# Two-layer trunk: differential attention, forget-gate attention, normalisation and gated feed-forward

A Trainium2 kernel in Tile, and a series of changes to it. Each change is traced through the code, then its result is given.

Layer 0 runs differential attention and layer 1 forget-gate attention over eight head pairs, and each layer ends in a normalised output projection and a gated feed-forward block computed as seven block products per half-split matrix. Most matmul operands are split into a high and a low F32R part, so that in `mm3` three products stand for one F32 product. `tick` and `tock` advance the scores, the softmax and the `Values` objects of a pair, while a generator in `fill` issues projection work between them. The down projection is a list of steps with loads, makes, products and drains hung on step numbers. Pools with a fixed number of slots per tag hold all tiles, and the data dependencies between engines are turned into semaphores automatically.

## The inputs

The reference program's inputs, by name, type and shape:

~~~text
x: float32 [1, 1024, 1024]
positions: int32 [1, 1024]
diff_w_qkv: float32 [1, 1024, 3072]
diff_lambda_q1: float32 [1, 64]
diff_lambda_k1: float32 [1, 64]
diff_lambda_q2: float32 [1, 64]
diff_lambda_k2: float32 [1, 64]
diff_subln_g: float32 [1, 128]
diff_w_o: float32 [1, 1024, 1024]
fox_w_in: float32 [1, 1024, 3088]
fox_b_f: float32 [1, 16]
fox_w_o: float32 [1, 1024, 1024]
mla_w_down: float32 [0, 1024, 672]
mla_q_norm_g: float32 [0, 384]
mla_kv_norm_g: float32 [0, 256]
mla_w_uq: float32 [0, 384, 1536]
mla_w_ukv: float32 [0, 256, 2048]
mla_w_o: float32 [0, 1024, 1024]
moba_w_qkv: float32 [0, 1024, 3072]
moba_w_o: float32 [0, 1024, 1024]
ffn_w_in: float32 [2, 1024, 5632]
ffn_conv_w: float32 [2, 3, 2816]
ffn_conv_b: float32 [2, 2816]
ffn_w_out: float32 [2, 2816, 1024]
ln1_g: float32 [2, 1024]
ln1_b: float32 [2, 1024]
ln2_g: float32 [2, 1024]
ln2_b: float32 [2, 1024]
~~~

## The kernel

This version passes the check below. Parts that the changes do not touch are left out, as marked.

~~~python
import math
from contextlib import ExitStack
from functools import partial
import numpy as np
import concourse.bass as bass
from concourse import mybir
F32 = mybir.dt.float32
F32R = mybir.dt.float32r
BF16 = mybir.dt.bfloat16
I32 = mybir.dt.int32
AF = mybir.ActivationFunctionType
ALU = mybir.AluOpType
AX = mybir.AxisListType
PSUM = bass.MemoryType.PSUM
DRAM = bass.MemoryType.DRAM
P = 128
S = 1024
D = 1024
KT = D // P
NP = 8
FF = 2816
NF = FF // P
DH = 64
ALPHA = math.sqrt(2.0)
LN_EPS = 1e-5
RMS_EPS = 1e-6
LAM_INIT = 0.2
BIG = 3.0e38
ROPE_THETA = 500000.0
AHEAD = 6
EARLY = 8
D_EV, D_ROT, D_CUT, D_TV = 1, 9, 14, 1
LAG, VLAG, W_C = 1, 0, 2
FL = 1
TR = ((0, 1), (2, 3, 4), (5, 6, 7), ())
PIN = 1
D_MV = 2
WARM, EARLY0 = 11, 4
D_RD = 4
PSF, PSN, PN17 = (0,), 3, 0
PN1, PN2, PN3 = 256, 0, 256
PF = (0, 0, 0, 0)
S2, S3 = 1, 0
M7, G4 = 15, 8
ORDER = (0, 2, 1, 3)
T_ST, N_R, N_A = 2, 4, 6
X0_A, X0_B, X1 = 1, 2.5, 12
W_V, FRAC = 1, 0
POOL_SUMS = (1, 2, 5, 6, 7)
class Trunk:
    def __init__(self, ctx, tc, ins, out):
        self.tc, self.nc = tc, tc.nc
        self.i, self.out = ins, out
        pool = lambda **k: ctx.enter_context(tc.tile_pool(**k))
        self.cp = pool(name="const", bufs=1)
        self.xp = pool(name="act", bufs=16)
        self.wp = pool(name="wgt", bufs=3)
        self.qp = pool(name="qkv", bufs=7)
        self.tp = pool(name="tmp", bufs=4)
        self.pp = pool(name="prob", bufs=5)
        self.tt = pool(name="probT", bufs=3)
        self.lp = pool(name="bcast", bufs=2)
        self.sp = pool(name="small", bufs=8)
        self.ps = pool(name="psS", bufs=2, space=PSUM)
        self.pm = pool(name="psM", bufs=4, space=PSUM)
        self.dr = pool(name="scr", bufs=1, space=DRAM)
        self.nid = 0
    def nm(self, s):
        self.nid += 1
        return f"{s}_{self.nid}"
    def small(self, w=1, tag="sm", bufs=8):
        return self.sp.tile([P, w], F32, tag=f"{tag}{w}", name=self.nm(tag), bufs=bufs)
    def tmp(self, dt=F32, pool=None, tag="t", **k):
        return (pool or self.tp).tile([P, 1024], dt, tag=tag, name=self.nm(tag), **k)
    def split(self, hi, lo, src, scale=None):
        nc = self.nc
        nc.scalar.activation(hi, src, AF.Copy, scale=1.0 if scale is None else scale)
        if scale is None:
            nc.vector.tensor_tensor(lo, src, hi.bitcast(F32), op=ALU.subtract)
        else:
            nc.vector.scalar_tensor_tensor(
                lo, src, scale, hi.bitcast(F32), op0=ALU.mult, op1=ALU.subtract)
    def mm3(self, out, wh, wl, xh, xl, start, stop, onto=False):
        mm = partial(self.nc.tensor.matmul, skip_group_check=onto)
        mm(out, wh, xh, start=start, stop=False)
        mm(out, wh, xl, start=False, stop=False)
        mm(out, wl, xh, start=False, stop=stop)
    def weight(self, src):
        return self.cut(self.fetch(src))
    def fetch(self, src):
        st = self.wp.tile([P, 1024], F32, tag="wst", name=self.nm("wst"), bufs=2)
        self.nc.sync.dma_start(st, src)
        return st
    def cut(self, st, alt=None):
        if alt:
            wh, wl = alt
        else:
            wh = self.wp.tile([P, 1024], F32R, tag="wh", name=self.nm("wh"))
            wl = self.wp.tile([P, 1024], F32R, tag="wl", name=self.nm("wl"))
        self.split(wh, wl, st)
        return wh, wl
    def consts(self):
        nc, cp, i = self.nc, self.cp, self.i
        self.ident = cp.tile([P, P], F32, name="ident")
        nc.sync.dma_start(self.ident, i["ident"])
        mask = self.spare()[:, :P]
        nc.sync.dma_start(mask, i["mask"])
        self.mask = cp.tile([P, 1024], BF16, name="mask")
        nc.gpsimd.memset(self.mask[:, :1024 - P], 0.0)
        nc.vector.tensor_scalar(self.mask[:, 1024 - P:], mask, -1.0, None, op0=ALU.mult)
        self.qz = [[cp.tile([P, P], F32R, name=f"qz{h}{b}") for b in range(2)] for h in range(2)]
        for h in range(2):
            for t in self.qz[h]:
                nc.gpsimd.memset(t[64 - 64 * h:128 - 64 * h, :].bitcast(F32), 0.0)
        self.nz = [0, 0]
        self.ones = cp.tile([P, P], F32, name="ones")
        nc.vector.memset(self.ones, 1.0)
        self.cw, self.cb = [], []
        for l in range(2):
            cw = cp.tile([P, NF, 3], F32, name=f"cw{l}")
            cb = cp.tile([P, NF], F32, name=f"cb{l}")
            nc.sync.dma_start(cw, i["cw"][l])
            nc.sync.dma_start(cb, i["cb"][l])
            self.cw.append(cw)
            self.cb.append(cb)
        self.eps_rms = cp.tile([P, 1], F32, name="eps_rms")
        nc.vector.memset(self.eps_rms, RMS_EPS)
        self.eps_ln = cp.tile([P, 1], F32, name="eps_ln")
        nc.vector.memset(self.eps_ln, LN_EPS)
        self.gsub = cp.tile([P, 1], F32, name="gsub")
        nc.sync.dma_start(self.gsub, i["subln"])
        nc.vector.tensor_scalar(self.gsub, self.gsub, (1.0 - LAM_INIT) * -0.5 / P, None, op0=ALU.mult)
    def lam(self):
# ... lines 134 to 136 left out
        d = self.cp.tile([P, 2], F32, name="lamd")
# ... lines 138 to 141 left out
        self.nlam = self.cp.tile([P, 1], F32, name="nlam")
        nc.vector.tensor_tensor(self.nlam, d[:, 1:2], d[:, 0:1], op=ALU.subtract)
        nc.vector.tensor_scalar(self.nlam, self.nlam, -LAM_INIT, None, op0=ALU.add)
    def spare(self, dt=F32):
        return self.qp.tile([P, 1024], dt, tag="q1", name=self.nm("sp"))
    def rope_angles(self):
        nc, q = self.nc, self.nc.gpsimd
        rot = self.rot = self.cp.tile([P, 2], F32, name="rot")
# ... lines 150 to 175 left out
    def rope_tables(self):
# ... lines 177 to 181 left out
        tab = self.lp.tile([P, 1024], F32, tag="lg", name="rope")
        turns = tab.rearrange("p (k s j) -> p s k j", s=2, j=P)
        self.cos, self.sin = turns[:, 0], turns[:, 1]
        dr = self.dr.tile([64, 1024], F32, name="rope")
# ... lines 186 to 193 left out
    def exp_table(self):
        nc = self.nc
        with self.tc.tile_critical():
            nc.scalar.preload_act_table_set("natural_log_exp_and_others")
            for t in self.angles[2:]:
                nc.scalar.copy(t[:, :1], t[:, :1])
    def xtile(self, which):
        return self.xp.tile([P, 512], F32R, tag=which, name=self.nm(which))
    def load_x(self, c, kts=range(0, KT, 2)):
        for kt in kts:
            st = self.tmp(pool=self.pp, tag="p")
# ... lines 205 to 211 left out
    def dense_steps(self, ps, wh, wl, c, m=P):
        for kt in range(KT):
            self.mm3(ps, wh[:, kt * m:kt * m + m], wl[:, kt * m:kt * m + m],
                     self.xh[kt, c], self.xl[kt, c], kt == 0, kt == KT - 1)
            yield
    def dense(self, *a):
        for _ in self.dense_steps(*a):
            pass
    def mbank(self):
        return self.pm.tile([P, 512], F32, tag="m", name=self.nm("m"))
    def sbank(self):
        return self.ps.tile([P, 1024], F32, tag="s", name=self.nm("s"))
    def qtile(self, par):
        return self.qp.tile([P, 1024], F32R, tag=f"q{par}", name=self.nm("q"))
    def split_q(self, par, src, lo, scale, sl):
        x, y = par
        self.split(x[:, sl], lo, src, scale)
        return x[:, sl], y[:, sl], lo
    def move_q(self, x, y, lo, l):
        dma = lambda d, s: self.nc.sync.dma_start(d.bitcast(F32), s.bitcast(F32))
        if l == 0:
# ... lines 233 to 239 left out
    def split_k(self, par, src, sl):
        a, b, lo = [t[:, sl] for t in par[:3]]
        self.split(a, lo, src)
        return (a, b, lo, par[3][:, sl] if len(par) > 3 else None)
    def move_k(self, a, b, lo, lo1):
        dma = lambda d, s: self.nc.sync.dma_start(d.bitcast(F32), s.bitcast(F32))
        dma(b[0:64], a[64:128])
        dma(b[64:128], a[64:128])
        dma(a[64:128], a[0:64])
        if lo1 is not None:
            dma(lo1[0:64], lo[64:128])
    def after(self, n, fn, *args):
        self.queue.append([n, partial(fn, *args)])
    def later(self, fn, *args):
        if self.fill is None:
            fn(*args)
        else:
            self.after(D_MV, fn, *args)
    def step(self):
        next(self.fill, None)
        self.pulse()
    def pulse(self):
        for e in self.queue:
            e[0] -= 1
        due = [e for e in self.queue if e[0] <= 0]
        self.queue = [e for e in self.queue if e[0] > 0]
        for e in due:
            e[1]()
    def ahead(self, i):
        if i < len(self.slabs):
            self.stage[i] = self.fetch(self.slabs[i])
    def ready(self, i):
        if i < len(self.slabs):
            self.w[i] = self.cut(self.stage.pop(i))
    def first_loads(self, pos):
        nc = self.nc
        st = [self.wp.tile([P, 1024], F32, tag="wst", name=self.nm("wst"), bufs=2) for _ in range(2)]
        for s in range(2):
            self.w[s] = [self.wp.tile([P, 1024], F32R, tag=t, name=self.nm(t)) for t in ("wh", "wl")]
# ... lines 279 to 289 left out
    def warm(self):
        nc = self.nc
        w = self.spare(BF16)[:, :512]
        nc.vector.memset(w, 0.0)
        ps = self.mbank()
        for _ in range(WARM):
            nc.tensor.matmul(ps, w[:, :P], w, start=True, stop=True)
# ... lines 297 to 379 left out
    def result(self, l, s, c, ps, dst, t):
        sl = slice(c * 512, c * 512 + 512)
        if dst is not None:
            self.nc.scalar.activation(dst[:, sl], ps, AF.Copy, scale=-DH ** -0.5 if s == 0 else 1.0)
        elif s == 0:
            lo = self.tp.tile([P, 512], F32R, tag="sq", name=self.nm("ql"), bufs=1)
            self.later(self.move_q, *self.split_q(t[:2], ps, lo, -DH ** -0.5, sl), l)
        else:
            self.later(self.move_k, *self.split_k((*t[2:5], t[7]), ps, sl))
    def halves(self, dst, t, c):
        sl = slice(c * 512, c * 512 + 512)
        q, k = dst[0][:, sl], dst[1][:, sl]
        self.later(self.move_q, *self.split_q(t[:2], q, q.bitcast(F32R), None, sl), 0)
        self.later(self.move_k, *self.split_k(t[2:5], k, sl))
# ... lines 394 to 405 left out
    def turn(self, dst, r, c):
        nc = self.nc
        t = r["t"][:, c * 512:c * 512 + 512]
        r1, r2 = [x.rearrange("p (k j) -> p k j", j=P) for x in (t[:, :256], t[:, 256:])]
        cs = slice(2 * c, 2 * c + 2)
        nc.vector.tensor_tensor(r2, r2, self.sin[:, cs], op=ALU.mult)
        nc.vector.tensor_tensor(r1, r1, self.cos[:, cs], op=ALU.mult)
        nc.vector.tensor_tensor(r2, r2, r1, op=ALU.add)
        for j, x in enumerate(dst[:2]):
            for h in range(2):
                rows = 64 * j + 32 * h
                nc.sync.dma_start(x[48:80, c * 512 + h * 256:c * 512 + h * 256 + 256], t[rows:rows + 32, 256:])
    def turn_v(self, l, g, vf, va, vb, wait=False):
        tb = self.mbank()
        for j in range(4):
            self.nc.tensor.transpose(tb[:, j * P:j * P + P],
                                     vf[:, (4 * g + j) * P:(4 * g + j + 1) * P], self.ident)
        if wait:
            self.after(D_TV, self.cut_v, l, g, tb, va, vb)
        else:
            self.cut_v(l, g, tb, va, vb)
    def cut_v(self, l, g, tb, va, vb):
        if l == 0:
            self.split(va[:, g * 512:g * 512 + 512], vb[:, g * 512:g * 512 + 512], tb)
        else:
            t3 = tb.rearrange("p (k d) -> p k d", k=4)
            v3 = [t.rearrange("p (k d) -> p k d", k=8)[:, 4 * g:4 * g + 4] for t in (va, vb)]
            for h in range(2):
                self.split(v3[h][:, :, 64 * h:64 * h + 64],
                           v3[h][:, :, 64 - 64 * h:128 - 64 * h], t3[:, :, 64 * h:64 * h + 64])
    def scores(self, q, kd, kl, h, qt, l):
        nc = self.nc
        qz = self.qz[h][self.nz[h] % 2]
        self.nz[h] += 1
        r = 0 if l else 64 * h
        nc.gpsimd.tensor_copy(qz[r:r + 64, :], q[r:r + 64, qt * P:qt * P + P])
        m = 66 if l else P
        ln = (qt + 1) * P
        sb = self.sbank()
        for c in range((ln + 511) // 512):
            ks = slice(c * 512, min(ln, c * 512 + 512))
            nc.tensor.matmul(sb[:, ks], q[:, qt * P:qt * P + P], kd[:, ks], start=True, stop=False)
            nc.tensor.matmul(sb[:, ks], qz[:m], kl[:m, ks], start=False, stop=True)
        return sb, ln
    def top(self, sb, ln):
        mn = self.small(tag="nm")
        self.nc.vector.tensor_tensor_reduce(sb[:, :ln], sb[:, :ln], self.mask[:, 1024 - ln:], 1.0, BIG,
                                            ALU.add, ALU.min, mn)
        return mn
    def groups(self, p):
        return ((0, 4), (4, 8)) if p < NP - 1 else ((0, 4), (4, 6), (6, 8))
    def diff_jobs(self, p, t):
        jobs = []
        for q0, q1 in self.groups(p):
            pts = []
            for qt in range(q0, q1):
                pr = {}
                jobs += [(qt, partial(self.diff_scores, p, t, qt, j, pr, pts)) for j in range(2)]
            jobs[-1] += (Values(self, 0, p, q0, q1, pts, t),)
        return jobs
    def ptile(self, l, p, h, qt):
        if l == 0:
            src = "tttp" "pppt" if p == NP - 1 else "hlpp" "pppp"
        elif p < NP - 1:
            src = ("hlpp" "pptp", "pthl" "pptp")[h]
        else:
            src = ("ttpp" "pptp", "ttpp" "tptp")[h]
        k = src[qt]
        if k in "hl":
            return self.tmp(pool=self.wp, tag="w" + k)
        return self.tmp() if k == "t" else self.tmp(pool=self.pp, tag="p")
    def diff_scores(self, p, t, qt, j, pr, pts):
        nc = self.nc
        sb, ln = self.scores(t[j], t[2 + j], t[4], j, qt, 0)
        mn, lsum = self.top(sb, ln), self.small(tag="ls")
        yield
        pt = self.tmp(pool=self.wp, tag="wst", bufs=2) if j else self.ptile(0, p, 0, qt)
        nc.scalar.activation(pt[:, :ln], sb[:, :ln], AF.Exp, bias=mn, scale=-1.0, accum_out=lsum)
        yield
        rs = self.small(tag="rs")
        nc.vector.reciprocal(rs, lsum)
        if j == 0:
            nc.vector.tensor_scalar(pt[:, :ln], pt[:, :ln], rs, None, op0=ALU.mult)
            pr["p"] = pt
        else:
            p0 = pr["p"][:, :ln]
            nc.vector.tensor_tensor(rs, rs, self.nlam, op=ALU.mult)
            nc.vector.scalar_tensor_tensor(p0, pt[:, :ln], rs, p0, op0=ALU.mult, op1=ALU.add)
            pts.append(pr["p"])
        yield
    def of_tile(self, p):
        if p not in self.ofs:
            self.ofs[p] = self.otile()
        return self.ofs[p]
    def diff_values(self, of, ob, q0, q1):
        nc, w = self.nc, (q1 - q0) * P
        osl = of[:, q0 * P:q1 * P]
        nc.scalar.copy(osl, ob[:, :w])
        rd = self.tp.tile([P, 512], F32, tag="sq", name=self.nm("sq"), bufs=1)[:, :w]
        nc.scalar.activation(rd, osl, AF.Square)
        for _ in range(1 + FL):
            yield
        ms = self.mbank()[:, :w]
        nc.tensor.matmul(ms, self.ones, rd, start=True, stop=True)
        nc.scalar.activation(rd, ms, AF.Ln, scale=1.0 / P, bias=self.eps_rms)
        nc.scalar.activation(rd, rd, AF.Exp, scale=-0.5)
        nc.vector.scalar_tensor_tensor(ms, ms, P * RMS_EPS, rd, op0=ALU.add, op1=ALU.mult)
        nc.vector.scalar_tensor_tensor(osl, osl, self.gsub, rd, op0=ALU.mult, op1=ALU.mult)
        nc.vector.tensor_tensor(ms, ms, rd, op=ALU.mult)
        nc.vector.scalar_tensor_tensor(osl, ms, -3.0 * P, osl, op0=ALU.add, op1=ALU.mult)
    def otile(self):
        return self.tp.tile([P, 1024], F32, tag="of", name=self.nm("of"), bufs=1)
    def gate_logits(self, c):
        nc = self.nc
        if c == 0:
            st = self.tmp()[:, :P]
            nc.sync.dma_start(st, self.i["wf"])
            self.wf = [self.cp.tile([P, 128], F32R, name=f"wf{j}") for j in range(2)]
            self.split(*self.wf, st)
            self.bf = self.cp.tile([16, 1], F32, name="bf")
            nc.sync.dma_start(self.bf, self.i["bf"])
            self.z = self.tmp()
            self.zd = self.dr.tile([16, 1024], F32, name="zd")
            self.tri = self.cp.tile([P, P], F32, name="tri")
            nc.sync.dma_start(self.tri, self.i["tri"])
        ps = self.mbank()
        for kt in range(KT):
            ws = slice(16 * kt, 16 * kt + 16)
            self.mm3(ps[:16], self.wf[0][:, ws], self.wf[1][:, ws], self.xh[kt, c], self.xl[kt, c],
                     kt == 0, kt == KT - 1)
        nc.vector.tensor_scalar(self.z[:16, c * 512:c * 512 + 512], ps[:16], self.bf, None, op0=ALU.add)
    def forget_gates(self):
        nc = self.nc
        nc.sync.dma_start(self.zd, self.z[:16])
        w = self.tmp(pool=self.pp, tag="p")
        z, e, u, l, c = [w[:, j * P:j * P + P] for j in range(5)]
        nc.sync.dma_start(z, self.zd.rearrange("h (b t) -> (h b) t", t=P))
        nc.vector.scalar_tensor_tensor(u, z, -1.0, z, op0=ALU.mult, op1=ALU.max)
        nc.scalar.activation(e, u, AF.Exp, scale=-1.0)
        nc.vector.tensor_scalar(u, e, 2.0, None, op0=ALU.add)
        nc.vector.reciprocal(u, u)
        nc.vector.tensor_tensor(e, e, u, op=ALU.mult)
        nc.vector.tensor_tensor(u, e, e, op=ALU.mult)
        nc.vector.tensor_scalar(l, u, 1.0 / 17, None, op0=ALU.mult)
        for k in (15, 13, 11, 9, 7, 5, 3, 1):
            nc.vector.scalar_tensor_tensor(l, l, 1.0 / k, u if k > 1 else e, op0=ALU.add, op1=ALU.mult)
        nc.vector.tensor_scalar(z, z, 0.0, None, op0=ALU.min)
        nc.vector.scalar_tensor_tensor(l, l, -2.0, z, op0=ALU.mult, op1=ALU.add)
        nc.vector.tensor_tensor_scan(c, self.ones, l, 0.0, op0=ALU.mult, op1=ALU.add)
        self.c, self.cw8 = c, w
    def forget_sums(self):
        nc, c = self.nc, self.c
        tb = self.mbank()
        nc.tensor.matmul(tb[:, 0:1], self.tri, c[:, P - 1:P], start=True, stop=True)
        nc.vector.tensor_scalar(c, c, tb[:, 0:1], None, op0=ALU.add)
        self.cd = self.dr.tile([2, 16, 1024], F32, name="cd")
        w = self.cw8
        hl = [w[:, j * P:j * P + P].bitcast(F32R) for j in (5, 6)]
        self.split(*hl, c)
        for j in range(2):
            nc.sync.dma_start(self.cd[j].rearrange("h (b t) -> (h b) t", t=P), hl[j].bitcast(F32))
    def load_c(self, p, t):
        for h in range(2):
            self.nc.sync.dma_start(t[(4, 7)[h]][64:66, :].bitcast(F32), self.cd[:, 2 * p + h, :])
    def fox_jobs(self, p, t):
        jobs = []
        for q0, q1 in self.groups(p):
            for h in range(2):
                pts = []
                jobs += [(qt, partial(self.fox_scores, p, h, t, qt, pts)) for qt in range(q0, q1)]
                jobs[-1] += (Values(self, 1, p, q0, q1, pts, t, h),)
        return jobs
    def fox_scores(self, p, h, t, qt, pts):
        nc = self.nc
        sb, ln = self.scores(t[h], t[2 + h], t[(4, 7)[h]], h, qt, 1)
        mn, lsum = self.top(sb, ln), self.small(tag="ls")
        yield
        pt = self.ptile(1, p, h, qt)
# ... lines 584 to 589 left out
        yield
    def fox_values(self, of, ob, q0, q1, h):
        r, w = 64 * h, (q1 - q0) * P
        osl = of[r:r + 64, q0 * P:q1 * P]
        self.nc.scalar.copy(osl, ob[64 - r:128 - r, :w])
        yield
        self.nc.vector.tensor_tensor(osl, ob[r:r + 64, :w], osl, op=ALU.add)
    def attention(self, l):
        nc = self.nc
        self.od = self.dr.tile([NP, P, 1024], F32, name=f"od{l}")
        tiles = lambda p: [self.qtile((p + l) % 2) for _ in range(7)] + (
            [self.lp.tile([P, 1024], F32R, tag="lg", name=self.nm("kl"))] if l else [])
# ... lines 602 to 628 left out
            def steps(goal):
                nonlocal done
                while done < min(goal - 0.5, n):
                    self.step()
                    done += 1
# ... lines 634 to 646 left out
        self.fill, n = self.out_late(l), 12
        while live or values:
            live, values = self.tick(live, values, None)
            values = self.tock(values)
            for _ in range(min(n, T_ST)):
                self.step()
                n -= 1
        for _ in range(n):
            self.step()
        self.load_o(7, self.ofs[NP - 1])
        for _ in self.fill:
            self.pulse()
    def tick(self, live, values, job):
        ready = []
        if job is not None:
            g = job[1]()
            next(g)
            live = live + [[g, 0, job[2] if len(job) > 2 else None]]
        for v in values:
            v.products()
        for v in values:
            v.evacuate()
        keep = []
        for e in live:
            e[1] += 1
            if e[1] == 1 + LAG:
                next(e[0])
            elif e[1] == 2 + LAG:
                next(e[0])
            if e[1] == 2 + LAG + VLAG:
                if e[2] is not None:
                    ready.append(e[2])
            else:
                keep.append(e)
        return keep, values + ready
    def coming(self, values):
        n = sum(v.left() for v in values)
        return min(n, 1 if values and values[0].l == 0 else 2)
    def tock(self, values):
        n = 1 if values and values[0].l == 0 else 2
        for v in values:
            n -= v.turn(n)
        for v in values:
            v.finish()
        return [v for v in values if not v.over]
    def accumulate(self, acc, ps, alpha):
        if alpha is None:
            self.nc.vector.tensor_tensor(acc, ps, acc, op=ALU.add)
        else:
            self.nc.vector.scalar_tensor_tensor(acc, acc, alpha, ps, op0=ALU.mult, op1=ALU.add)
    def fetch_o(self, l, k):
        t = self.lp.tile([P, 1024], F32, tag="lg", name=self.nm("og")) if l == 0 and k < 2 else self.tmp()
        self.nc.sync.dma_start(t, self.od[k])
        self.og[k] = t
    def load_o(self, k, src=None, cs=(0, 1)):
        src = self.og[k] if src is None else src
        for c in cs:
            self.oh[k, c], self.ol[k, c] = self.xtile("xh"), self.xtile("xl")
            self.split(self.oh[k, c], self.ol[k, c], src[:, c * 512:c * 512 + 512])
    def o_lhs(self, k, tt):
        ts = slice(tt % 4 * P, tt % 4 * P + P)
        return self.oh[k, tt // 4][:, ts], self.ol[k, tt // 4][:, ts]
    def acc_tiles(self, l, src):
        acc = []
        for tt in range(8):
            a = self.qp.tile([P, 1024], F32, tag=f"q{self.own}", name=self.nm("acc")) if tt < 7 else \
                self.tmp(pool=self.pp, tag="p")
            self.nc.sync.dma_start(a, src[tt])
            acc.append(a)
        return acc
    def accumulate(self, tt, n, ps, alpha, norm=None):
        a = self.acc[tt][:, n * 512:n * 512 + 512]
        self.nc.vector.scalar_tensor_tensor(
            a, a, alpha, ps, op0=ALU.mult, op1=ALU.add,
            **({} if norm is None else {"accum_out": norm.sums[:, tt, n:n + 1]}))
    def out_mm(self, ps, k, tt, n, first, last):
        wh, wl = self.w[24 + k]
        ns = slice(n * 512, n * 512 + 512)
        self.mm3(ps, *self.o_lhs(k, tt), wh[:, ns], wl[:, ns], k == first, k == last)
# ... lines 726 to 761 left out
    def out_late(self, l):
# ... lines 763 to 768 left out
        def finished(tt, n, ps):
            self.after(1, self.accumulate, tt, n, ps, 1.0, norm)
            if n:
                st = []
                self.after(2, lambda: st.append(norm.stats(tt)))
                self.after(N_R, lambda: norm.root(st[0]))
                self.after(N_A, lambda: norm.apply(st[0], tt))
        for k in range(4, 7):
# ... lines 777 to 779 left out
            if k == 4:
                self.w[31] = self.cut(self.stage.pop(31), [
                    self.tt.tile([P, 1024], F32R, tag="pt", name=self.nm("wa")) for _ in range(2)])
# ... lines 783 to 799 left out
        self.w.clear()
    def transposes(self, acc, c, kts=range(KT), pair=False):
        for kt in kts:
            tb = self.sbank()[:, :512] if pair else self.mbank()
            for j in range(4):
                self.nc.tensor.transpose(tb[:, j * P:j * P + P],
                                         acc[4 * c + j][:, kt * P:kt * P + P], self.ident)
            h, l = self.xtile("xh"), self.xtile("xl")
            self.split(h, l, tb)
            self.xh[kt, c], self.xl[kt, c] = h, l
    def turned(self, kt, c):
        tb = self.mbank()
        for j in range(4):
            self.nc.tensor.transpose(tb[:, j * P:j * P + P],
                                     self.acc[4 * c + j][:, kt * P:kt * P + P], self.ident)
        return tb
    def x_first(self, kt):
        tb = self.turned(kt, 0)
        if kt % 2 == 0:
            self.xf[kt] = self.tmp(pool=self.pp, tag="p")
        self.nc.scalar.copy(self.x_raw(kt), tb)
        self.x_split(1 + kt // 4, kt % 4, tb)
    def x_raw(self, kt):
        return self.xf[kt - kt % 2][:, kt % 2 * 512:kt % 2 * 512 + 512]
# ... lines 824 to 827 left out
        def t1(i):
            if i % 2 == 0:
                sums.append(self.tmp())
            sub(s1(i), self.turned(i, 1), self.x_raw(i))
            self.x_split(5, i, s1(i))
        def t2(i):
            tb = self.turned(i + 4, 1)
            sub(s1(i), tb, s1(i))
            self.x_split(3, i, tb)
        def t3(i):
            sub(self.x_raw(i), s1(i), self.x_raw(i))
            self.x_split(7, i, self.x_raw(i))
        def t4(i):
            sub(self.x_raw(i + 4), self.x_raw(i + 4), s1(i))
            self.x_split(4, i, self.x_raw(i + 4))
# ... lines 843 to 848 left out
    def x_split(self, m, i, src):
        if m in (1, 3, 5, 7):
            h, l = self.xtile("xh"), self.xtile("xl")
        else:
            par = self.own if m == 6 or (m == 4 and i < 3) else 1 - self.own
            hl = self.qtile(par)
            h, l = hl[:, :512], hl[:, 512:]
        self.split(h, l, src)
        self.x[m, i] = h, l
    def up_operand(self, g, u, m):
# ... lines 859 to 870 left out
        hl = self.wp.tile([P, 1024], F32R, tag="wh" if self.flip else "wl", name=self.nm("wo"))
        self.split(hl[:, :512], hl[:, 512:], src)
        return hl
    def up_steps(self, l, acc):
# ... lines 875 to 882 left out
        def make(f, m):
            d = st.setdefault(f, {})
            if m == 1:
                d["wg"] = self.tmp(pool=self.tt, tag="pt") if f == 2 else \
                    self.wp.tile([P, 1024], F32, tag="wst", name=self.nm("wg"), bufs=2)
# ... lines 888 to 910 left out
        def take(f, m):
# ... lines 912 to 914 left out
            if m == 1:
                d["g"] = self.qp.tile([P, 1024], F32, tag=f"q{1 - self.own}", name=self.nm("sg")) \
# ... lines 917 to 924 left out
        def takes(f, m):
# ... lines 926 to 932 left out
            if m == 4 and f > 1:
                self.gated(l, f, st.pop(f))
            elif f == 2 and m in (6, 3):
                self.gated(l, m == 3, st.pop(m == 3))
        return [([partial(make, *x)], partial(product, *x), partial(takes, *x)) for x in seq]
    def ffn(self, l):
        return Ffn(self, self.up_steps(l, self.acc), *self.down_steps(l))
    def gated(self, l, f, d):
# ... lines 941 to 951 left out
            with self.tc.tile_critical():
                nc.scalar.preload_act_table_set("natural_log_exp_and_others")
                nc.scalar.copy(t[:, :1], t[:, :1])
        k = f % (NF // 2)
        nc.vector.scalar_tensor_tensor(t[:, :512], t[:, :512], -1.0, d["b"][:, 512:], op0=ALU.mult, op1=ALU.mult)
        nc.vector.tensor_tensor(t[:, 512:], t[:, 512:], d["b"][:, :512], op=ALU.mult)
        nc.sync.dma_start(self.ad[f], t)
        last = f > NF - 3
        e = (self.tmp() if last else g)[:, :512]
        nc.vector.tensor_tensor(e, t[:, :512], t[:, 512:], op=ALU.add)
        def adds():
            for out, x in ((self.ad[k][:, 512:], t[:, 512:]), (self.sd["6"][k], t[:, 512:]), (self.sd["3"][k], e)):
                nc.gpsimd.dma_start(out, x, accum_op=ALU.add)
        if f == k:
            for r in ("6", "7", "3"):
                nc.sync.dma_start(self.sd[r][k], e)
        elif last:
            self.late_adds.append(adds)
        else:
            adds()
    def down_steps(self, l):
        nc = self.nc
        H = NF // 2
        a, b, acc = {}, {}, []
        self.norm2, self.late_adds = None, []
        outs = {1: (0, 0), 2: (0, 0), 6: (0, 1), 5: (1, 1), 7: (1, 1), 3: (0, 1), 4: (1, 0)}
        onto = {6: 1, 7: 1, 4: 1, 3: 5}
        passes = ((1, 2), (6, 5), (7, 3), (4,))
        seq = [m for ms in passes for m in ms]
        first = {outs[m]: m for m in reversed(seq)}
        last = {outs[m]: m for m in seq}
        at = {}
        def when(i, fn, *args):
            at.setdefault(i, []).append(partial(fn, *args))
        lo, hi = slice(0, 512), slice(512, 1024)
        w = self.i["wd"][l]
        n_h = 0
        def strip(name, dt=F32):
            nonlocal n_h
            n_h += 1
            return self.xp.tile([P, 512], dt, tag=("xl", "xh")[n_h % 2], name=self.nm(name))
        def load_a(m, k):
            a[m, k] = strip("ha")
            nc.sync.dma_start(a[m, k], self.sd[str(m)][k] if m in (3, 6, 7) else
                              self.ad[k + (0 if m in (1, 5) else H)][:, lo if m < 3 else hi])
        def load_b(n, k):
            def load(t, r):
                b[r, k] = t
                nc.sync.dma_start(t, w[(r // 10 - 1) * H + k][:, lo if r % 10 == 1 else hi])
            if n < 0 and k % 2 == 0:
                self.pair = self.wp.tile([P, 1024], F32, tag="wst", name=self.nm("wb"), bufs=2) if k % 4 else \
                    self.tmp(pool=self.tt, tag="pt")
            for r in ((11,), (12, 22), (22, 12), (21,), (21,))[n]:
                load(self.pair[:, k % 2 * 512:k % 2 * 512 + 512] if n < 0 else strip("wb"), r)
        def sub(dst, x, y):
            nc.vector.tensor_tensor(dst, x, y, op=ALU.subtract)
            return dst
        def minus(dst, x, y):
            nc.vector.scalar_tensor_tensor(dst, x, -1.0, y, op0=ALU.mult, op1=ALU.subtract)
            return dst
# ... lines 1012 to 1023 left out
        def make(m, k):
            nonlocal n_a
            if m == 4 and k >= H - 3:
                at, bt = [[strip("oa", F32R) for _ in range(2)] for _ in range(2)]
            else:
                self.flip = not self.flip
                bt = self.wp.tile([P, 1024], F32R, tag="wh" if self.flip else "wl", name=self.nm("wo"))
                j = n_a % 6
                n_a += 1
                at = self.qtile(1 - self.own) if j == 0 else \
                    self.tp.tile([P, 1024], F32R, tag="of", name=self.nm("oa"), bufs=1) if j == 1 else \
                    self.pp.tile([P, 1024], F32R, tag="p", name=self.nm("oa"))
# ... lines 1036 to 1039 left out
        banks = {}
        def product(m, ks):
            more = m in onto
            if ks[0] == 0:
# ... lines 1044 to 1061 left out
        def drain(m, j):
            r, c = outs[m]
            t = acc[4 * r + j][:, c * 512:c * 512 + 512]
            nc.vector.scalar_tensor_tensor(
                t, t, ALPHA if first[r, c] == m else 1.0, banks[m][j], op0=ALU.mult, op1=ALU.subtract,
                **({"accum_out": self.norm2.sums[:, 4 * r + j, c:c + 1]} if last[r, c] == m else {}))
            if m == 4:
                st.append(self.norm2.stats(4 + j))
# ... lines 1070 to 1080 left out
        LEAD, G = 10, 2
        steps, start = [], 0
        for n, ms in enumerate(passes):
            g = G4 if n == 3 else G
            groups = [(k,) for k in range(H - g)] + [tuple(range(H - g, H))]
            for ks in groups:
                for j, m in enumerate(ms):
                    mk = [(m, k) for k in ks] if n in (0, 3) else \
                        [(x, k) for k in ks for x in ms[::-1]] if j == 0 else []
                    steps.append(([partial(make, *x) for x in mk], partial(product, m, ks),
                                  partial(drain, m, 3) if ks[-1] == H - 1 and m != 4 else None))
            for k in range(H):
                i = start + (min(len(ms) * k, len(ms) * len(groups) - 1) - LEAD if n < 3 else k - 10)
                for m in ms:
                    when(i, load_a, m, k)
                when(i, load_b, n, k)
                if n == 0:
                    when(i - 1 if k > 5 else -11, load_b, -1, k)
            start = len(steps)
        def load_acc(tt):
            acc.append(self.qp.tile([P, 1024], F32, tag=f"q{self.own}", name=self.nm("acc")) if tt < 7 else
                       self.tmp(pool=self.pp, tag="p"))
            self.acc = acc
        def half(tt, c):
            cs = slice(c * 512, c * 512 + 512)
            nc.sync.dma_start(acc[tt][:, cs], self.hs[tt][:, cs])
        for tt in range(8):
            when(4, load_acc, tt)
            when(11 + tt if tt < 4 else 20 + tt, half, tt, int(tt > 3))
            when((30 if tt < 4 else 44) + tt, half, tt, int(tt < 4))
        def norm():
            self.norm2 = Norm(self, acc, "ln2", l)
        when(6, norm)
        for j in range(2):
            when(9 + 3 * j, lambda j=j: self.late_adds[j]())
        m6 = len(steps) - (H + 1 - G4)
        when(m6 + S2, lambda: self.norm2.root(st[0]))
        for tt in range(4):
            when(m6 + S2 + S3 + tt // 2, lambda tt=tt: self.norm2.apply(st[0], tt))
        if l == 0:
            self.xh, self.xl = {}, {}
        return steps, at
    def run(self):
        dram = lambda n, k: self.dr.tile([k, P, 1024], F32, name=n)
        self.hd, self.hs = dram("hd", 8), dram("hs", 8)
        self.ad = [self.dr.tile([P, 1024], F32, name=f"ad{f}") for f in range(NF)]
        self.sd = {r: [self.dr.tile([P, 512], F32, name=f"sd{r}{k}") for k in range(NF // 2)] for r in "673"}
        self.resid = self.i["x"].rearrange("(t p) d -> t p d", p=P)
        for l in range(2):
            self.own = (NP + l) % 2
            self.attention(l)
            self.ff.run()
            self.resid = self.hd
class Values:
    def __init__(self, k, l, p, q0, q1, pts, t, h=0):
        self.k, self.l, self.p, self.pts, self.h = k, l, p, pts, h
        self.q0, self.q1, self.per = q0, q1, 4 // (q1 - q0)
        self.last = q1 == 8 and h == l
        self.v = t[5 + h:6 + h] if l else t[5:7]
        self.kp, self.tb, self.hl, self.ob, self.end, self.over = 0, [], [], None, None, False
    def left(self):
        return -((self.kp - self.q1) // self.per)
    def turn(self, n):
        m = 0
        while m < n and self.kp < self.q1:
            self.turn_one()
            m += 1
        return m
# ... lines 1149 to 1159 left out
    def evacuate(self):
        k = self.k
        for tb, w, parts in self.tb:
            hl = k.tt.tile([P, 1024], F32R, tag="pt", name=k.nm("pt"))
            k.split(hl[:, :w], hl[:, 512:512 + w], tb[:, :w])
            self.hl.append((hl, parts))
        self.tb = []
    def products(self):
        k, mm, width = self.k, self.k.nc.tensor.matmul, (self.q1 - self.q0) * P
        if self.hl and self.ob is None:
            self.ob = k.mbank()
        for hl, parts in self.hl:
            for kt, col, q in parts:
                n = width - q
                o, vs = self.ob[:, q:width], slice(kt * P, kt * P + P)
                h, l = hl[:, col:col + n], hl[:, 512 + col:512 + col + n]
                first, last = kt == 0, kt == self.q1 - 1
                if self.l == 0:
                    k.mm3(o, self.v[0][:, vs], self.v[1][:, vs], h, l, first, last)
                else:
                    mm(o, self.v[0][:, vs], h, start=first, stop=False)
                    mm(o, self.v[0][:, vs], l, start=False, stop=last)
                if last:
                    a = k.of_tile(self.p), self.ob, self.q0, self.q1
                    self.end = k.diff_values(*a) if self.l == 0 else k.fox_values(*a, self.h)
                    self.ob = None
        self.hl = []
    def finish(self):
        if self.end is not None and next(self.end, True):
            self.over = True
            if self.last and self.p < NP - 1:
                self.k.nc.sync.dma_start(self.k.od[self.p], self.k.ofs.pop(self.p))
class Ffn:
    def __init__(self, k, up, down, at):
        self.k, self.steps, self.at, self.up = k, up + down, at, len(up)
        self.makes, self.first, self.made = [], [], 0
        for mk, _, _ in self.steps:
            self.first.append(len(self.makes))
            self.makes += mk
    def make(self, n):
        while self.made < min(len(self.makes), n):
            self.made += 1
            self.makes[self.made - 1]()
    def run(self):
        self.k.x_second()
        last = None
        for i, (_, run, after) in enumerate(self.steps):
            for fn in self.at.get(i - self.up, ()):
                fn()
# ... lines 1209 to 1218 left out
class Norm:
    def __init__(self, k, acc, which, l):
        self.k, self.acc, self.which, self.l = k, acc, which, l
        nc = k.nc
        self.sums = k.sp.tile([P, 8, 2], F32, tag="sums", name=k.nm("sums"), bufs=2)
        self.g, self.b = [k.lp.tile([P, 1024], F32, tag="lg", name=k.nm("lg")) for _ in range(2)]
        nc.sync.dma_start(self.g, k.i[f"{which}_g"][l:l + 1].broadcast_to([P, 1024]))
        nc.sync.dma_start(self.b, k.i[f"{which}_b"][l:l + 1].broadcast_to([P, 1024]))
        nc.scalar.activation(self.g, self.g, AF.Copy, scale=-0.5)
        self.final = which == "ln2" and l == 1
    def norm(self, tt):
        st = self.stats(tt)
        self.root(st)
        self.apply(st, tt)
    def tiles(self, t0, n=1):
        k = self.k
        return (t0, [k.small(tag="nm") for _ in range(n)],
                *[k.small(n, f"n{j}", 4 if n == 1 else 1) for j in range(3)])
    def stats(self, tt, st=None):
# ... lines 1238 to 1243 left out
        junk = k.tp.tile([P, 1024], BF16, tag="sq", name=k.nm("junk"), bufs=1)
        nc.scalar.activation(junk, self.acc[tt], AF.Square, bias=nm, accum_out=v)
        return st
    def root(self, st):
        nc, (_, _, v, y, t) = self.k.nc, st
        nc.scalar.activation(y, v, AF.Ln, scale=1.0 / D, bias=self.k.eps_ln)
        nc.scalar.activation(y, y, AF.Exp, scale=-0.5)
        nc.vector.tensor_scalar(v, v, 1.0 / D, LN_EPS, op0=ALU.mult, op1=ALU.add)
        if v.shape[1] == 1:
            nc.vector.scalar_tensor_tensor(t, y, v, y, op0=ALU.mult, op1=ALU.mult)
        else:
            nc.vector.tensor_tensor(t, y, y, op=ALU.mult)
            nc.vector.tensor_tensor(t, t, v, op=ALU.mult)
        nc.vector.scalar_tensor_tensor(y, t, -3.0, y, op0=ALU.add, op1=ALU.mult)
# ... lines 1258 to 1287 left out
    def slabs(w):
        k, n = w.shape
        return np.ascontiguousarray(
            w.reshape(KT, P, n // P, P).transpose(2, 1, 0, 3).reshape(n // P, P, KT * P))
# ... lines 1292 to 1326 left out
def kernel(**inputs):
# ... lines 1328 to 1332 left out
    aps = {k: nc.dram_tensor(f"in_{k}", v.shape, mybir.dt.from_np(v.dtype), kind="ExternalInput").ap()
           for k, v in arrays.items()}
    out = nc.dram_tensor("out", (S, D), F32, kind="ExternalOutput").ap()
# ... lines 1336 to 1341 left out
~~~

## The check

Each version is built for the chip and then run in the instruction-level simulator with its race detector on. The run must end, and the outputs must be finite and agree with the reference within bounds. A version can fail by a data race (a PSUM bank conflict among them), a semaphore race, a deadlock, NaN or inf, wrong values, a read of memory that it has not written, or a refusal by the build. The simulator fills memory that was never written with NaN and refuses most reads of bytes that still belong to an earlier tile. Tile gives a tile its slot at its first write; tiles of one tag take their slots in the order in which the code first writes them, while other ready work may be reordered; a deadlock over slots is found when the kernel is built.

## Change 1, to the kernel above

~~~diff
--- before.py
+++ after.py
@@ -1107,12 +1107,10 @@
         for tt in range(8):
             when(4, load_acc, tt)
             when(11 + tt if tt < 4 else 20 + tt, half, tt, int(tt > 3))
-            when((30 if tt < 4 else 44) + tt, half, tt, int(tt < 4))
+            when((28 if tt < 4 else 44) + tt, half, tt, int(tt < 4))
         def norm():
             self.norm2 = Norm(self, acc, "ln2", l)
         when(6, norm)
-        for j in range(2):
-            when(9 + 3 * j, lambda j=j: self.late_adds[j]())
         m6 = len(steps) - (H + 1 - G4)
         when(m6 + S2, lambda: self.norm2.root(st[0]))
         for tt in range(4):
~~~

The change removes the loop in `down_steps` that called the two closures in `late_adds` at steps 9 and 12, and moves the loads of the second halves of `acc[0]` to `acc[3]` two steps earlier. Two things are to be checked: whether each closure in `late_adds` still runs before `load_a` reads what it updates, and whether each moved `half` precedes the `drain` that uses it.

`gated` sets `last = f > NF - 3`, true for f = 20 and 21 of 22, which gives k = 9 and 10. For those two it runs `self.late_adds.append(adds)` in place of `adds()`. Each closure would add into `self.ad[k][:, 512:]`, `self.sd["6"][k]` and `self.sd["3"][k]`. The removed loop held the only printed line that called the closures. Nothing adds the f = 20 and 21 terms any more, while `load_a` still reads these tensors for m = 5, 6 and 3. At k = 9 and 10 it finds only what f = 9 and 10 stored, which is written and finite.

The moved loads fill columns 512 to 1023 of `acc[0]` to `acc[3]` at steps 28 to 31. `outs` sends m = 6 there first. Each of the first three passes has 20 steps, so the last group of m = 6 is step 38, and its `drain` follows. The drains of m = 1 and 2 use columns 0 to 511. This place holds.

Three of seven products have wrong operands in two of eleven slices, so the outputs are wrong.

Verdict: it gives wrong values.

Result: the version gave wrong values.

~~~text
output 0 (1, 1024, 1024): relative error 1.053e-01 (under 2e-2 is asked for); farthest at (0, 746, 439): 0.02950271964073181 for 1.147247076034546
~~~

## Change 2, to the kernel above

~~~diff
--- before.py
+++ after.py
@@ -113,8 +113,8 @@
             for t in self.qz[h]:
                 nc.gpsimd.memset(t[64 - 64 * h:128 - 64 * h, :].bitcast(F32), 0.0)
         self.nz = [0, 0]
-        self.ones = cp.tile([P, P], F32, name="ones")
-        nc.vector.memset(self.ones, 1.0)
+        self.ones = cp.tile([P, P], F32R, name="ones")
+        nc.vector.memset(self.ones.bitcast(F32), 1.0)
         self.cw, self.cb = [], []
         for l in range(2):
             cw = cp.tile([P, NF, 3], F32, name=f"cw{l}")
@@ -497,21 +497,32 @@
         if p not in self.ofs:
             self.ofs[p] = self.otile()
         return self.ofs[p]
-    def diff_values(self, of, ob, q0, q1):
+    def diff_values(self, of, ob, q0, q1, p):
         nc, w = self.nc, (q1 - q0) * P
         osl = of[:, q0 * P:q1 * P]
         nc.scalar.copy(osl, ob[:, :w])
-        rd = self.tp.tile([P, 512], F32, tag="sq", name=self.nm("sq"), bufs=1)[:, :w]
-        nc.scalar.activation(rd, osl, AF.Square)
+        sq = self.tp.tile([P, 512], F32, tag="sq", name=self.nm("sq"), bufs=1)[:, :w]
+        nc.scalar.activation(sq, osl, AF.Square)
+        last = p == NP - 1
+        if not last:
+            hl = self.lp.tile([P, 1024], F32R, tag="lg", name=self.nm("hl"))
+            h, l = hl[:, :w], hl[:, 512:512 + w]
+            self.split(h, l, sq)
         for _ in range(1 + FL):
             yield
         ms = self.mbank()[:, :w]
-        nc.tensor.matmul(ms, self.ones, rd, start=True, stop=True)
+        if last:
+            nc.tensor.matmul(ms, self.ones.bitcast(F32), sq, start=True, stop=True)
+            rd = self.tt.tile([P, 1024], F32, tag="pt", name=self.nm("rd"))[:, :w]
+        else:
+            nc.tensor.matmul(ms, self.ones, h, start=True, stop=False)
+            nc.tensor.matmul(ms, self.ones, l, start=False, stop=True)
+            rd = self.lp.tile([P, 1024], F32, tag="lg", name=self.nm("rd"))[:, :w]
         nc.scalar.activation(rd, ms, AF.Ln, scale=1.0 / P, bias=self.eps_rms)
         nc.scalar.activation(rd, rd, AF.Exp, scale=-0.5)
-        nc.vector.scalar_tensor_tensor(ms, ms, P * RMS_EPS, rd, op0=ALU.add, op1=ALU.mult)
+        nc.scalar.activation(sq, rd, AF.Square)
         nc.vector.scalar_tensor_tensor(osl, osl, self.gsub, rd, op0=ALU.mult, op1=ALU.mult)
-        nc.vector.tensor_tensor(ms, ms, rd, op=ALU.mult)
+        nc.vector.scalar_tensor_tensor(ms, ms, P * RMS_EPS, sq, op0=ALU.add, op1=ALU.mult)
         nc.vector.scalar_tensor_tensor(osl, ms, -3.0 * P, osl, op0=ALU.add, op1=ALU.mult)
     def otile(self):
         return self.tp.tile([P, 1024], F32, tag="of", name=self.nm("of"), bufs=1)
@@ -551,7 +562,7 @@
             nc.vector.scalar_tensor_tensor(l, l, 1.0 / k, u if k > 1 else e, op0=ALU.add, op1=ALU.mult)
         nc.vector.tensor_scalar(z, z, 0.0, None, op0=ALU.min)
         nc.vector.scalar_tensor_tensor(l, l, -2.0, z, op0=ALU.mult, op1=ALU.add)
-        nc.vector.tensor_tensor_scan(c, self.ones, l, 0.0, op0=ALU.mult, op1=ALU.add)
+        nc.vector.tensor_tensor_scan(c, self.ones.bitcast(F32), l, 0.0, op0=ALU.mult, op1=ALU.add)
         self.c, self.cw8 = c, w
     def forget_sums(self):
         nc, c = self.nc, self.c
@@ -665,7 +676,8 @@
         for v in values:
             v.products()
         for v in values:
-            v.evacuate()
+            if v.l == 0:
+                v.evacuate()
         keep = []
         for e in live:
             e[1] += 1
@@ -686,6 +698,9 @@
         n = 1 if values and values[0].l == 0 else 2
         for v in values:
             n -= v.turn(n)
+        for v in values:
+            if v.l:
+                v.evacuate()
         for v in values:
             v.finish()
         return [v for v in values if not v.over]
@@ -1181,7 +1196,7 @@
                     mm(o, self.v[0][:, vs], l, start=False, stop=last)
                 if last:
                     a = k.of_tile(self.p), self.ob, self.q0, self.q1
-                    self.end = k.diff_values(*a) if self.l == 0 else k.fox_values(*a, self.h)
+                    self.end = k.diff_values(*a, self.p) if self.l == 0 else k.fox_values(*a, self.h)
                     self.ob = None
         self.hl = []
     def finish(self):
~~~

The change stores `ones` as F32R, sums the squares in `diff_values` from a split pair in "lg", gives `rd` its own tile, and evacuates layer 1's `Values` in `tock`. Two things are to be checked: whether "lg" has a slot for `hl` and then `rd` beside its other holders, and whether each `tb` is evacuated after `turn` fills it and before `products` needs `hl`.

`hl` is first written by `self.split(h, l, sq)` and last read by `nc.tensor.matmul(ms, self.ones, l, start=False, stop=True)`. `rd` is first written from `ms`, after that product, and last read before the generator ends. The two are never live together, so one "lg" slot carries both. `rope` holds the other while `turn` reads `self.cos` and `self.sin`. `fetch_o` fills its "lg" tiles from `self.od[0]` and `self.od[1]`, and `load_o` reads them out without touching `hl` or `rd`. `out_late`, where `norm` is used, starts after the last job of pair 7, when pair 6 has made its last `rd`, and the `kl` tiles are layer 1's. The last pair asks for no "lg" slot: it makes no `hl`, and `rd` is a "pt" tile, whose readers need no other "pt" tile. `sq` keeps its own tag over the span that `rd` had there.

For layer 1, `tock` calls `v.turn(n)` and then `v.evacuate()`; `v.products()` reads `self.hl` in the next `tick`. Layer 0 keeps its call in `tick`, behind `products`. `evacuate` ends with `self.tb = []`, so each `tb` is copied once, after it is filled and before its `hl` is used. Ones are exact in F32R, and `h` plus `l` sum to `sq` up to the rounding of `l`.

Verdict: it passes the check.

Result: the version passed the check.

## Change 3, on top of change 2

~~~diff
--- before.py
+++ after.py
@@ -442,8 +442,10 @@
         m = 66 if l else P
         ln = (qt + 1) * P
         sb = self.sbank()
-        for c in range((ln + 511) // 512):
-            ks = slice(c * 512, min(ln, c * 512 + 512))
+        w = ln // 2 if ln == 640 else 512
+        sb = sb[:, 512 - w:512 - w + ln]
+        for c in range(0, ln, w):
+            ks = slice(c, min(ln, c + w))
             nc.tensor.matmul(sb[:, ks], q[:, qt * P:qt * P + P], kd[:, ks], start=True, stop=False)
             nc.tensor.matmul(sb[:, ks], qz[:m], kl[:m, ks], start=False, stop=True)
         return sb, ln
@@ -531,8 +533,9 @@
         if c == 0:
             st = self.tmp()[:, :P]
             nc.sync.dma_start(st, self.i["wf"])
-            self.wf = [self.cp.tile([P, 128], F32R, name=f"wf{j}") for j in range(2)]
-            self.split(*self.wf, st)
+            self.wf = self.tt.tile([P, 1024], F32R, tag="pt", name="wf")[:, :48 * KT].rearrange("p (k n) -> p k n", k=KT)
+            nc.gpsimd.memset(self.wf[:, :, 16:32].bitcast(F32), 0.0)
+            self.split(self.wf[:, :, :16], self.wf[:, :, 32:], st.rearrange("p (k n) -> p k n", k=KT))
             self.bf = self.cp.tile([16, 1], F32, name="bf")
             nc.sync.dma_start(self.bf, self.i["bf"])
             self.z = self.tmp()
@@ -541,10 +544,13 @@
             nc.sync.dma_start(self.tri, self.i["tri"])
         ps = self.mbank()
         for kt in range(KT):
-            ws = slice(16 * kt, 16 * kt + 16)
-            self.mm3(ps[:16], self.wf[0][:, ws], self.wf[1][:, ws], self.xh[kt, c], self.xl[kt, c],
-                     kt == 0, kt == KT - 1)
-        nc.vector.tensor_scalar(self.z[:16, c * 512:c * 512 + 512], ps[:16], self.bf, None, op0=ALU.add)
+            both = self.wf[:, kt], self.xh[kt, c]
+            high = self.wf[:, kt, :16], self.xl[kt, c]
+            for i, (w, x) in enumerate((both, high) if kt == 0 else (high, both)):
+                nc.tensor.matmul(ps[:w.shape[1]], w, x, start=kt + i == 0, stop=kt == KT - 1 and i == 1)
+        z = self.z[:16, c * 512:c * 512 + 512]
+        nc.vector.tensor_scalar(z, ps[:16], self.bf, None, op0=ALU.add)
+        nc.vector.tensor_tensor(z, ps[32:48], z, op=ALU.add)
     def forget_gates(self):
         nc = self.nc
         nc.sync.dma_start(self.zd, self.z[:16])
@@ -562,7 +568,7 @@
             nc.vector.scalar_tensor_tensor(l, l, 1.0 / k, u if k > 1 else e, op0=ALU.add, op1=ALU.mult)
         nc.vector.tensor_scalar(z, z, 0.0, None, op0=ALU.min)
         nc.vector.scalar_tensor_tensor(l, l, -2.0, z, op0=ALU.mult, op1=ALU.add)
-        nc.vector.tensor_tensor_scan(c, self.ones.bitcast(F32), l, 0.0, op0=ALU.mult, op1=ALU.add)
+        nc.vector.tensor_tensor_scan(c, self.ones, l, 0.0, op0=ALU.mult, op1=ALU.add)
         self.c, self.cw8 = c, w
     def forget_sums(self):
         nc, c = self.nc, self.c
@@ -676,8 +682,7 @@
         for v in values:
             v.products()
         for v in values:
-            if v.l == 0:
-                v.evacuate()
+            v.evacuate()
         keep = []
         for e in live:
             e[1] += 1
@@ -698,9 +703,6 @@
         n = 1 if values and values[0].l == 0 else 2
         for v in values:
             n -= v.turn(n)
-        for v in values:
-            if v.l:
-                v.evacuate()
         for v in values:
             v.finish()
         return [v for v in values if not v.over]
~~~

The change cuts 640-column scores into two equal parts, packs the gate weights, 48 columns for each `kt`, into one "pt" tile, passes `ones` to the scan uncast, and evacuates both layers in `tick`. Two things are to be checked: whether every product in `scores` and `gate_logits` accumulates within one bank on bits its group started, and whether "pt" can spare a slot until `wf` is last read.

`sbank` spans 1024 F32 columns, two banks of 512. At qt = 4, `ln` is 640 and `w` 320, so `sb` becomes columns 192 to 831 and its parts are 192 to 511 and 512 to 831, one per bank. Each part has its own `start=True` over 128 partitions and one product onto it. Other lengths keep parts of at most 512 from column 0. In `gate_logits`, `both` writes 48 partitions, quadrants 0 and 1. The Trainium skill's page "PSUM — Partial Sum Buffer" states that a starting matmul clears the bits of the quadrants it writes. At kt = 0 `both` goes first, so it opens the two quadrants, and each `high`, 16 partitions of quadrant 0, adds there. `z` then sums rows 0 to 15 and rows 32 to 47.

`wf` keeps one of three "pt" slots until the last `both` of c = 1, and its readers need no other "pt" tile. In layer 1 `tock` allows two turns, hence two `hl` tiles. `products` reads them in a `tick` before `evacuate` writes new ones. Two and `wf` make three; where `wa` of `out_late` holds two, a second `hl` gets its slot once `products` has read the first.

Verdict: it passes the check.

Result: the version passed the check.

## Change 4, on top of change 2

~~~diff
--- before.py
+++ after.py
@@ -501,7 +501,10 @@
         nc, w = self.nc, (q1 - q0) * P
         osl = of[:, q0 * P:q1 * P]
         nc.scalar.copy(osl, ob[:, :w])
-        sq = self.tp.tile([P, 512], F32, tag="sq", name=self.nm("sq"), bufs=1)[:, :w]
+        hl = self.lp.tile([P, 1024], F32, tag="lg", name=self.nm("sq")) if p < NP - 1 else \
+            self.tt.tile([P, 1024], F32, tag="pt", name=self.nm("sq"))
+        rd, sq = hl[:, :w], hl[:, 512:512 + w]
+        h, l = rd.bitcast(F32R), sq.bitcast(F32R)
         nc.scalar.activation(sq, osl, AF.Square)
         last = p == NP - 1
         if not last:
~~~

The change takes `sq` in `diff_values` from half of a new "lg" or "pt" tile instead of the "sq" tag, leaving the later allocations of `hl` and `rd` in place. Two things are to be checked: whether "lg" with two slots can hold `sq` and `hl` beside whatever else lives there, such as the `rope` table, and whether "pt" can hold `sq` and `rd` when `last`.

`sq` lies in an "lg" tile that `nc.scalar.activation(sq, osl, AF.Square)` writes first. `self.split(h, l, sq)` then writes `hl`, a second "lg" tile, while `sq` is still needed behind `ms`. The tag has two slots, and `rope` holds one, since `turn` reads `self.cos` and `self.sin` for the pairs to come. In pair 0 `sq` takes the other slot, and `hl` waits for `sq` or `rope`.

`sq` is free only after `ms`, whose first matmul reads `h` in `hl`. `rope` is free only after the last pair's `turn`. Rotated tiles leave through `halves` into `t`, and from pair 2 on `t` needs the seven slots of pair p − 2. Pair 0 keeps two of its own, those of `t[5:7]`, until `products` of group (4, 8). That group enters eight jobs, so eight ticks, after (0, 4), while this `ms` comes in the `tock` seven ticks after (0, 4) enters. Its `ob` is thus a later "m" tile than `ms` and cannot be written before it. `ms` waits for `hl`, and the circle is closed.

The "pt" branch serves p = 7 and plays no part in this circle.

Verdict: it deadlocks.

Result: the version deadlocked.

~~~text
DeadlockException: Deadlock detected!
Tile hl_188_1040 (needed by I-1041, InstActivation from kernel.py::77) is waiting for a slot of tag 'lg' of pool 'bcast' (bufs=2); all of that tag's slots are held by rope_262, sq_187_1038.
Tile p_265_1330 (needed by I-1331, InstActivation from kernel.py::483) is waiting for a slot of tag 'p' of pool 'prob' (bufs=5); all of that tag's slots are held by p_143_827, p_160_901, p_176_990, p_194_1082, p_249_1265.
Tile s_267_1342 (needed by I-1343, InstMatmult from kernel.py::447) is waiting for a slot of tag 's' of pool 'psS' (bufs=2); all of that tag's slots are held by s_253_1283, s_260_1314.
Tile wh_301_1507 (needed by I-1509, InstActivation from kernel.py::77) is waiting for a slot of tag 'wh' of pool 'wgt' (bufs=3); all of that tag's slots are held by wh_177_998, wh_217_1144, wh_227_1182.
[cut]
~~~

## Change 5, on top of change 2

~~~diff
--- before.py
+++ after.py
@@ -501,23 +501,24 @@
         nc, w = self.nc, (q1 - q0) * P
         osl = of[:, q0 * P:q1 * P]
         nc.scalar.copy(osl, ob[:, :w])
-        sq = self.tp.tile([P, 512], F32, tag="sq", name=self.nm("sq"), bufs=1)[:, :w]
+        last = p == NP - 1
+        if last:
+            sq = self.tt.tile([P, 1024], F32, tag="pt", name=self.nm("sq"))
+        else:
+            hl, sq = [self.lp.tile([P, 1024], d, tag="lg", name=self.nm("sq")) for d in (F32R, F32)]
+            h, l = hl[:, :w], hl[:, 512:512 + w]
+        rd, sq = sq[:, :w], sq[:, 512:512 + w]
         nc.scalar.activation(sq, osl, AF.Square)
-        last = p == NP - 1
         if not last:
-            hl = self.lp.tile([P, 1024], F32R, tag="lg", name=self.nm("hl"))
-            h, l = hl[:, :w], hl[:, 512:512 + w]
             self.split(h, l, sq)
         for _ in range(1 + FL):
             yield
         ms = self.mbank()[:, :w]
         if last:
             nc.tensor.matmul(ms, self.ones.bitcast(F32), sq, start=True, stop=True)
-            rd = self.tt.tile([P, 1024], F32, tag="pt", name=self.nm("rd"))[:, :w]
         else:
             nc.tensor.matmul(ms, self.ones, h, start=True, stop=False)
             nc.tensor.matmul(ms, self.ones, l, start=False, stop=True)
-            rd = self.lp.tile([P, 1024], F32, tag="lg", name=self.nm("rd"))[:, :w]
         nc.scalar.activation(rd, ms, AF.Ln, scale=1.0 / P, bias=self.eps_rms)
         nc.scalar.activation(rd, rd, AF.Exp, scale=-0.5)
         nc.scalar.activation(sq, rd, AF.Square)
~~~

The change puts `rd` and `sq` of `diff_values` into the halves of one tile, from "pt" for the last pair and otherwise from "lg", where `hl` is a second tile. Two things are to be checked: whether both "lg" slots can be had at once while the `rope` table or `fetch_o` may use that tag, and whether `rd` and `sq` never overwrite each other's live columns.

For p < 7 the list makes `hl` and the tile of `rd` and `sq`, both with tag "lg". A slot goes to the first write, and that is `nc.scalar.activation(sq, osl, AF.Square)`. `self.split(h, l, sq)` next writes `hl` while reading `sq`, so both tiles must be live at once. "lg" has two slots, and `rope` holds one as long as any pair's `turn` is to come. In pair 0 `sq` takes the second and `hl` gets none.

The tile of `sq` is read last behind `ms`, and the first matmul of `ms` reads `h` in `hl`. `rope` waits for the last `turn`; rotated tiles drain through `halves` into `t`, whose seven slots per tag pair 2 must take over from pair 0. Pair 0 releases the last two of them, those of `t[5:7]`, after `products` of group (4, 8). Its `ob` follows `ms` in the order of tag "m", because the group enters eight ticks on and `ms` stands in the `tock` seven ticks on. So `ob` waits for `ms`, and `ms` for `hl`: a deadlock.

`rd` has columns 0 to w − 1 and `sq` begins at 512, with w at most 512; this place holds.

Verdict: it deadlocks.

Result: the version deadlocked.

~~~text
DeadlockException: Deadlock detected!
Tile sq_187_1038 (needed by I-1041, InstActivation from kernel.py::77) is waiting for a slot of tag 'lg' of pool 'bcast' (bufs=2); all of that tag's slots are held by rope_262, sq_188_1039.
Tile p_264_1329 (needed by I-1330, InstActivation from kernel.py::483) is waiting for a slot of tag 'p' of pool 'prob' (bufs=5); all of that tag's slots are held by p_143_827, p_160_901, p_176_990, p_194_1082, p_248_1264.
Tile s_266_1341 (needed by I-1342, InstMatmult from kernel.py::447) is waiting for a slot of tag 's' of pool 'psS' (bufs=2); all of that tag's slots are held by s_252_1282, s_259_1313.
Tile wh_300_1506 (needed by I-1508, InstActivation from kernel.py::77) is waiting for a slot of tag 'wh' of pool 'wgt' (bufs=3); all of that tag's slots are held by wh_177_998, wh_216_1143, wh_226_1181.
[cut]
~~~

## Change 6, on top of change 3

~~~diff
--- before.py
+++ after.py
@@ -568,7 +568,7 @@
             nc.vector.scalar_tensor_tensor(l, l, 1.0 / k, u if k > 1 else e, op0=ALU.add, op1=ALU.mult)
         nc.vector.tensor_scalar(z, z, 0.0, None, op0=ALU.min)
         nc.vector.scalar_tensor_tensor(l, l, -2.0, z, op0=ALU.mult, op1=ALU.add)
-        nc.vector.tensor_tensor_scan(c, self.ones, l, 0.0, op0=ALU.mult, op1=ALU.add)
+        nc.vector.tensor_tensor_scan(c, self.ones.bitcast(F32), l, 0.0, op0=ALU.mult, op1=ALU.add)
         self.c, self.cw8 = c, w
     def forget_sums(self):
         nc, c = self.nc, self.c
@@ -682,7 +682,8 @@
         for v in values:
             v.products()
         for v in values:
-            v.evacuate()
+            if v.l == 0:
+                v.evacuate()
         keep = []
         for e in live:
             e[1] += 1
@@ -703,6 +704,9 @@
         n = 1 if values and values[0].l == 0 else 2
         for v in values:
             n -= v.turn(n)
+        for v in values:
+            if v.l:
+                v.evacuate()
         for v in values:
             v.finish()
         return [v for v in values if not v.over]
~~~

The change gives `ones` its F32 bitcast back in the scan and moves layer 1's `evacuate` from `tick` to `tock`, after `turn`, leaving layer 0's in `tick`. Two things are to be checked: whether every layer 1 `tb` is evacuated once and before the `products` call that needs its `hl`, and whether the three "pt" slots and the PSUM banks suffice in the new order.

`tock` runs `n -= v.turn(n)` over all values, then `v.evacuate()` where `v.l` is set, then `v.finish()`. `tick` starts its job, runs `v.products()` and now evacuates only where `v.l == 0`. A layer 1 `tb` is therefore filled and copied in one `tock`, and its `hl` is read by `products` in the next `tick`. `evacuate` ends with `self.tb = []`, and it is the only call for layer 1, so each `tb` is copied once. A value is dropped only when `end` is done, which needs the product of kt = q1 − 1, so no `tb` is left behind. The scan's bitcast views the same 4-byte ones.

In layer 1 `turn` gets n = 2, shared by all values. The version it starts from held these `tb` tiles into the next `tick`; here they are read before the `tock` ends, so no bank is held longer. At most two `hl` tiles stand between a `tock` and the next `products`. With `wf` that is three "pt" slots; beside the two `wa` tiles of `out_late` the second `hl` waits for the first. `products` reads `hl` and `v`, writes `ob` and needs no other "pt" tile, so each slot comes back.

Verdict: it passes the check.

Result: the version passed the check.
